# A change to a kernel

A Trainium2 kernel in raw Bass. Each change is traced through the code before it is run; then its result is given, and at the end why.

## The inputs

From the reference program:

~~~python
D_MODEL = 1024
BATCH = 1
SEQ = 256
DEPTH = 2
CTX_LEN = 256
GRID_W = 64
EPS = 1e-6
MLA_HEADS = 4
MLA_Q_RANK = 256
MLA_KV_RANK = 128
MLA_NOPE = 64
MLA_ROPE = 32
MLA_V = 64
ROPE_BASE = 10000.0
Q_BLOCK = 128
NA_HEADS = 4
NA_DIM = 64
NA_KR = 8
NA_KC = 16
ML_HEADS = 4
ML_QK = 64
ML_V = 128
ML_CHUNK = 128
N_EXPERTS = 16
D_EXPERT = 1024
EC_FACTOR = 2
MLA_W = MLA_HEADS * MLA_V
NA_W = NA_HEADS * NA_DIM
ML_W = ML_HEADS * ML_V
IN_SIZES = (MLA_Q_RANK, MLA_KV_RANK, MLA_ROPE,
            NA_W, NA_W, NA_W,
            ML_HEADS * ML_QK, ML_HEADS * ML_QK, ML_W, ML_W, 4 * ML_HEADS,
            3 * D_MODEL)
D_IN = sum(IN_SIZES)
kernel_name = 'hybrid_mla_natten_mlstm_ecmoe_diffusion'
_drawn_inputs = setup_inputs
def setup_inputs(seed: int = 0) -> dict:
    key = jax.random.key(seed)
    ks = iter(jax.random.split(key, 32))
    nrm = lambda shape, scale: jax.random.normal(next(ks), shape, jnp.float32) * scale
    L, D = DEPTH, D_MODEL
    f_bias = jnp.linspace(3.0, 6.0, ML_HEADS)
    gate_base = jnp.concatenate([jnp.zeros(ML_HEADS), f_bias, jnp.zeros(ML_HEADS), f_bias])
    return {
        'x': nrm((BATCH, SEQ, D), 1.0),
        'c': nrm((BATCH, D), 1.0),
        'ctx': nrm((BATCH, CTX_LEN, D), 1.0),
        'c_ctx': nrm((D,), 1.0),
        'w_mod': nrm((L, D, 6 * D), 0.5 * D ** -0.5),
        'b_mod': nrm((L, 6 * D), 0.02),
        'g_pre1': 1.0 + nrm((L, D), 0.02),
        'g_post1': 1.0 + nrm((L, D), 0.02),
        'g_pre2': 1.0 + nrm((L, D), 0.02),
        'g_post2': 1.0 + nrm((L, D), 0.02),
        'w_in': nrm((L, D, D_IN), D ** -0.5),
        'g_q': 1.0 + nrm((L, MLA_Q_RANK), 0.02),
        'g_kv': 1.0 + nrm((L, MLA_KV_RANK), 0.02),
        'w_uq': nrm((L, MLA_Q_RANK, MLA_HEADS, MLA_NOPE + MLA_ROPE), MLA_Q_RANK ** -0.5),
        'w_ukv': nrm((L, MLA_KV_RANK, MLA_HEADS, MLA_NOPE + MLA_V), MLA_KV_RANK ** -0.5),
        'rpb': nrm((L, NA_HEADS, 2 * NA_KR - 1, 2 * NA_KC - 1), 0.1),
        'b_ml_gates': gate_base + nrm((L, 4 * ML_HEADS), 0.1),
        'g_ml': 1.0 + nrm((L, ML_W), 0.02),
        'w_br_mla': nrm((L, MLA_W, D), MLA_W ** -0.5),
        'w_br_na': nrm((L, NA_W, D), NA_W ** -0.5),
        'w_br_ml': nrm((L, ML_W, D), ML_W ** -0.5),
        'w_out': nrm((L, D, D), D ** -0.5),
        'w_router': nrm((L, D, N_EXPERTS), D ** -0.5),
        'w_e1': nrm((L, N_EXPERTS, D, D_EXPERT), D ** -0.5),
        'w_e3': nrm((L, N_EXPERTS, D, D_EXPERT), D ** -0.5),
        'w_e2': nrm((L, N_EXPERTS, D_EXPERT, D), D_EXPERT ** -0.5),
    }
def setup_inputs(seed=0):
    import zlib
    import numpy as np
    out = dict(_drawn_inputs(seed))
    spreads = {}
    factors = {'g_post2': 3.091, 'g_q': 7.716, 'g_kv': 2.715, 'rpb': 5.281}
    for name, (base, spread) in spreads.items():
        noise = np.random.default_rng([zlib.crc32(name.encode()), seed]).standard_normal(out[name].shape)
        drawn = base * np.exp(spread * noise) if base else spread * noise
        out[name] = jnp.asarray(drawn.astype(out[name].dtype))
    for name, factor in factors.items():
        out[name] = (out[name] * factor).astype(out[name].dtype)
    return out
~~~

## The kernel

This version passes the check below. Parts that the changes do not touch are left out, as marked.

~~~python
from contextlib import ExitStack
import numpy as np
import concourse.bass as bass
from concourse import mybir
F32 = mybir.dt.float32
ALU = mybir.AluOpType
ACT = mybir.ActivationFunctionType
AX = mybir.AxisListType
P = 128
D = 1024
KD = D // P
CTX = 256
SEQ = 256
T = CTX + SEQ
# ... lines 15 to 25 left out
N_EXP = 16
# ... lines 27 to 29 left out
SLOT = 2048
BLK = SLOT // KD
# ... lines 32 to 34 left out
def rope_table():
    t = np.arange(SEQ)
# ... lines 37 to 40 left out
    cos = np.repeat(np.cos(ang)[:, None], 2, 1).reshape(ROPE, SEQ)
    sin = np.stack([-np.sin(ang), np.sin(ang)], 1).reshape(ROPE, SEQ)
# ... lines 43 to 51 left out
        self.ns = len(self.streams)
# ... lines 53 to 59 left out
LAYER0 = dict(
    params_mg=16, params=64, wgp_ready=1, wuqr_ready=1, v_ones=1, rel_loaded=16 * 2 * HEADS, rel_ready=1,
# ... lines 62 to 68 left out
    x_post1=4, x_post2=4, logit_parts=2, lgT_ready=2, logits=2, logits_used=4, lg_shift=1, lg_exp=1, choice_ready=2, choice_tr=2,
    hot_ready=16, rows_scaled=16, weighted=4, gathered=16, gt_tr=4, gt_ready=4, xs_lat=8, xs_ctx=8, silu=N_EXP,
    hid_ready=N_EXP, hid_tr=N_EXP, hidT_ready=N_EXP, y_taken=N_EXP + 1, y_parts=1,
    scattered=32, ya_added=25, post2_squared=5,
)
def before(name, l):
    return LAYER0[name] * l
# ... lines 76 to 113 left out
def _assign_banks():
    turn = 0
    for i, name in enumerate(FIRST_PROJECTIONS + (ORDERS[0] + ORDERS[1])[len(FIRST_PROJECTIONS):]):
        if i < len(FIRST_PROJECTIONS):
            b = (4, 7, 0, 1, 2, 3)[i]
        elif i >= len(PROJECTIONS) and name in ("mk0", "mk1"):
            b = 4 + 2 * int(name[2])
        elif i == len(PROJECTIONS):
            b = 5
        elif name[:2] in ("nq", "nk", "nv"):
            b = 7
        else:
            b = turn % 4
            turn += 1
        same = [i for i, c in enumerate(PROJECTION_BANK) if c == b]
        BANK_USED_BY.append(same[-1] if same else None)
        PROJECTION_BANK.append(b)
_assign_banks()
def pj_index(l, name):
    if l == 0 and name in FIRST_PROJECTIONS:
        return FIRST_PROJECTIONS.index(name)
    return l * len(PROJECTIONS) + ORDERS[l].index(name)
GROUPS = N_EXP // GROUP
EXPERT_LOADS = []
for _e in range(N_EXP + 1):
    if _e < N_EXP:
        EXPERT_LOADS += [(_e, m, q) for m in range(2) for q in range(4)]
    if _e:
        EXPERT_LOADS += [(_e - 1, 2, q) for q in range(4)]
BASE = []
_n = 0
# ... lines 145 to 155 stand in the diff
    for l in range(2):
        spare = [None] * len(ring_loads(l)) + [SPARE[l].get(j) for j in range(len(EXPERT_LOADS))]
        for name in spare:
            slot = name
            if name is None:
                slot, turn = turn % SLOTS, turn + 1
            count[slot] = count.get(slot, 0) + 1
            PREVIOUS.append(last.get(slot))
            last[slot] = len(SLOT_OF)
            SLOT_OF.append(slot)
            USE.append(count[slot])
_assign_slots()
EARLY_ORDER = ("P1", "P2", "P6", "P5", "P7", "P3", "P4")
LATE_ORDER = ("P1", "P2", "P5", "P6", "P3", "P4", "P7")
EARLY, BLOCKS = 4, 13
L_TOKENS = (T, SEQ)
def gate_block(l, n):
    n -= 1
    return BASE[l] + ring_loads(l).index(("in", l, C_BG + n % 3 * D + n // 3 * BLK if n >= 0 else C_MO + BLK, BLK))
def order_of(n):
    return EARLY_ORDER if n < EARLY else LATE_ORDER
def product_done(l, n, name):
    return before("products", l) + 7 * n + 1 + order_of(n).index(name)
def added_before(l, n):
    return before("gate_added", l) + (3 * n if n <= EARLY else 3 * EARLY + 4 * (n - EARLY))
def copied_before(l, n):
    return before("part_copied", l) + 4 * n + (2 if n >= EARLY else 0)
def product_banks(n):
    if n < EARLY:
# ... lines 185 to 196 left out
def max_load(layer, u):
    return BASE[layer] + ring_loads(layer).index(("max", layer, u // 4))
def issue_order(l):
# ... lines 200 to 203 left out
    ring = [e for e in experts if e[1] not in SPARE[l]]
    if l == 0:
        mods = [(("mod4", l, k), None) for k in range(KD)]
        order += mods[:4] + [(("gate1", l), None)] + ring[:3] + mods[4:] + pick(SPARE_ORDER[0]) + ring[3:7] + pick(SPARE_ORDER[1]) + ring[7:]
        return order
    return order[:-4] + pick(SPARE_ORDER[2][:3]) + order[-4:] + [(("gate1", l), None)] + pick(SPARE_ORDER[2][3:]) + ring[:3] + pick(SPARE_ORDER[3]) + \
        ring[3:7] + pick(SPARE_ORDER[4]) + ring[7:]
def expert_load(l, e, m, q):
    return BASE[l] + len(ring_loads(l)) + EXPERT_LOADS.index((e, m, q))
def backbone(nc, x, c, ctx, c_ctx, w_mod, b_mod, g_pre1, g_post1, g_pre2, g_post2, w_in, g_q, g_kv, w_uq, w_ukv,
             rpb, b_ml_gates, g_ml, w_br_mla, w_br_na, w_br_ml, w_out, w_router, w_e1, w_e3, w_e2, rope, out):
    with ExitStack() as stack:
# ... lines 216 to 218 left out
        def sem(name):
            if name not in sems:
                sems[name] = stack.enter_context(nc.semaphore(name))
            return sems[name]
        layers = [Layer(0), Layer(1)]
        X = sb("X", 4, D)
        ring = sb("ring", SLOTS, SLOT)
        held = sb("held", SLOT)
# ... lines 227 to 233 left out
        mixer_consts = sb("mixer_consts", 2176)
        mask_f = mixer_consts[:, 0:512]
        mask_b = mixer_consts[:, 512:1152]
        wukv = mixer_consts[:, 1152:1664].rearrange("p (a n) -> p a n", a=2)
        rope_t = mixer_consts[:, 1664:2176].rearrange("p (a n) -> p a n", a=2)
# ... lines 239 to 245 left out
        vrow = sb("vrow", P)
        vcol = sb("vcol", 32)
        cT = sb("cT", KD, 32)
# ... lines 249 to 256 left out
        arena = sb("arena", ARENA)
        def view(at, *dims):
            n = int(np.prod(dims))
            assert at + n <= ARENA, (at, dims)
            v = arena[:, at:at + n]
            if len(dims) == 1:
                return v
            names = "abcde"[:len(dims)]
            return v.rearrange(f"p ({' '.join(names)}) -> p {' '.join(names)}",
                               **{k: d for k, d in zip(names, dims)})
# ... lines 267 to 269 left out
        first_mq = view(16400, SLOT)
        ctx_acc = X[:, 0:2, :].rearrange("p a d -> p (a d)")
        first_acc = [[view(4096, SLOT), view(6144, SLOT)], [None, ctx_acc]]
# ... lines 273 to 279 left out
        hml = view(12304, 4, HEADS, ML_V)
        E = [view(14352 + 2048 * b, 4, T) for b in range(2)]
        rI, rF, rA, rS, rG = (view(18448 + 512 * b, T) for b in range(5))
        rM = rA
        R3 = view(21008, 3, T)
        gcol = view(22544, 4, 64)
        enm = view(22800, 4, 64)
        xn1 = view(12304, 4, D)
        junk1 = view(19968, D)
        cq = view(10240, 2, T)
        ckv = view(11264, T)
        sq = view(21520, 3, T)
        rs2 = [view(11776, T), view(23056, T)]
        qT = view(12304, HEADS, T)
        kT = view(16400, HEADS, T)
        vM = view(22544, 4, HEADS * 64)
        krt = view(9728, 2, SEQ)
        kr_a, kr_b = (krt[64:96, b, :] for b in range(2))
        qrt = view(21520, HEADS, SEQ)
        nq = view(18448, 2, T)
        nk = view(19472, 2, T)
        nv = view(20496, 4, HEADS * 64)
        early = [view(at, T) for at in (10240, 10752, 11264, 11776, 21520, 22032, 22544, 23568)]
        BT = view(8192, HEADS, 6, GRID_W)
        Pa = [view(14352 + 512 * b, T) for b in range(2)]
        PT = [view(15376 + 512 * b, T) for b in range(2)]
        branches = [view(12304 + 4096 * b, SLOT).rearrange("p (k n) -> p k n", k=KD) for b in range(2)]
        merged = view(8192, KD, T)
        mod_acc = [view(20992, SLOT), view(18448, SLOT)]
# ... lines 309 to 315 stand in the diff
                [view(8192 + 1024 * b, KD, GROUP, 32) for b in range(2)]]
        Yg = view(12288, 2, D)
        Ya = view(14336, 4, D)
        sghs, hids, hidTs = ([view(18432 + 512 * b, 512), view(18432 + 256 * b, 256)] for b in range(3))
# ... lines 320 to 334 stand in the diff
        def token_quarters(l):
            n = L_TOKENS[l] // 2
            return [hT[:, 4 * kh:4 * kh + 4, T - L_TOKENS[l] + n * th:T - L_TOKENS[l] + n * th + n] for th in range(2) for kh in range(2)]
        def token_sums_of(l):
            if l:
                return [hT[:, 4 * kh:4 * kh + 4, P * th:P * th + P] for th in range(2) for kh in range(2)]
            A21 = token_quarters(0)[2]
            return [v.rearrange("p (k t) -> p k t", k=4) for v in (held[:, 0:1024], held[:, 1024:2048], wuq_flat)] + [A21]
        def weight_sums_of(l, n):
            if l:
                return [mT[:, :, 0:P], mT[:, :, P:2 * P], view(6144, 4, T)[:, :, 0:P]]
            places = mixer_consts[:, 1152:1664], view(9728 if n < EARLY else 23056, 512), mod_tmp
            return [v.rearrange("p (k n) -> p k n", k=4) for v in places]
        sg_m = [view(14352 + 512 * b, T) for b in range(4)]
        def quarters(w):
            v = w.rearrange("p (k n) -> p k n", k=KD)
            return [v[:, 4 * kh:4 * kh + 4, P * fh:P * fh + P] for kh in range(2) for fh in range(2)]
        ps = stack.enter_context(nc.psum_tensor("ps", [P, 8, 512], F32))
        COL_C, COL_GQ, COL_GKV, COL_GML = 0, 16, 20, 22
        def mod_col(l, vec, k, s):
            return modT[:, l, vec // 2, k % 4, 2 * (vec % 2) + k // 4, s:s + 1]
        SH1, SC1, GT1, SH2, SC2, GT2 = range(6)
        spare_slots = {"held": held[:, :], **{f"mix{i}": view(SLOT * i, SLOT) for i in range(4)},
                       "ctx_rows": X[:, 0:2, :].rearrange("p a d -> p (a d)"), "mixer_consts": mixer_consts[:, 0:SLOT],
                       "old_rows": shared[:, 1024:3072], "params": shared[:, 3072:5120],
                       "ya0": view(14336, SLOT), "ya1": view(16384, SLOT), "yg": view(12288, SLOT),
# ... lines 361 to 366 stand in the diff
        maxima = nc.dram_tensor("maxima", [2, 2 * HEADS, T], F32)
        gates1 = nc.dram_tensor("gates1", [2, 2, D], F32)
        used = sem("weights_used")
        small = sem("small_loaded")
        block = stack.enter_context(nc.Block())
        @block.sync
        def _(sp):
            for s, src in ((1, x), (0, ctx)):
                sp.dma_start(X[:, 2 * s:2 * s + 2, :], src.rearrange("a (c p) d -> p (a c) d", p=P)).then_inc(sem("x_loaded"), 16)
            sp.dma_start(vrow[0:8, :], c.rearrange("a (k p) -> (a k) p", p=P)).then_inc(small, 16)
            sp.dma_start(vrow[8:16, :], c_ctx.rearrange("(k p) -> k p", p=P)).then_inc(small, 16)
            sp.dma_start(vrow[16:20, :], g_q.rearrange("l (k p) -> (l k) p", p=P)).then_inc(small, 16)
            sp.dma_start(vrow[20:22, :], g_kv).then_inc(small, 16)
# ... lines 380 to 386 stand in the diff
                elif name == "held":
                    if l:
                        sp.wait_ge(used, expert_load(0, *EXPERT_LOADS[120]) + 1)
                    else:
                        sp.wait_ge(sem("mg_branch"), 24)
                elif name == "ctx_rows":
                    sp.wait_ge(sem("h1_tr"), 2 * 2)
                    sp.wait_ge(sem("mod_summed"), 5)
                elif name == "mixer_consts" and l == 0:
                    sp.wait_ge(sem("mg_branch"), 24)
                elif name == "mixer_consts":
                    sp.wait_ge(sem("roped"), before("roped", l) + 1)
                    sp.wait_ge(sem("proj_ready"), pj_index(l, "v3") + 1)
                elif name == "old_rows":
                    sp.wait_ge(sem("mod_tr"), 6 if l else 4)
                    if l == 0:
                        sp.wait_ge(sem("mod_row"), 5)
                elif name == "params":
                    sp.wait_ge(sem("logit_parts"), before("logit_parts", l) + 2)
                elif name == "ya0":
                    if l:
                        sp.wait_ge(sem("merged"), before("merged", l) + KD)
                    else:
                        sp.wait_ge(sem("x_post1"), 2)
                elif name in ("ya1", "gains"):
                    sp.wait_ge(sem("x_post1"), before("x_post1", l) + layers[l].nt)
                elif name == "yg":
                    sp.wait_ge(sem("n2_rstd"), before("n2_rstd", l) + layers[l].nt)
                    sp.wait_ge(sem("mod_summed"), 4)
                elif name == "xst1":
# ... lines 417 to 419 left out
            def load(n, dst, src):
                if isinstance(SLOT_OF[n], str):
                    spare_free(0 if n < BASE[1] else 1, SLOT_OF[n])
                elif PREVIOUS[n] is not None:
                    sp.wait_ge(used, PREVIOUS[n] + 1)
                sp.dma_start(dst, src).then_inc(landed(n), 16)
            for l in range(2):
                n_ring, n_expert = BASE[l], BASE[l] + len(ring_loads(l))
                for (kind, lw, *a), j in issue_order(l):
                    if kind == "mod4":
# ... lines 430 to 433 left out
                        sp.dma_start(spare_slots[f"mix{a[0] % 4}"], w_mod[1, a[0] * P:(a[0] + 1) * P, g * SLOT:(g + 1) * SLOT])\
                            .then_inc(sem(f"weights_landed_mix{a[0] % 4}"), 16)
                        continue
                    if kind == "gate1":
# ... lines 438 to 440 left out
                        for s in layers[l].streams:
                            sp.dma_start(G1[:, s, :], gates1[l, s:s + 1, :].to_broadcast([P, D])).then_inc(sem(f"gate1_landed_{s}"), 16)
# ... lines 443 to 472 left out
                    elif kind == "modcols":
                        q, k = lw, a[0]
                        if q == 1 and k == 0:
                            for w, col in ((first_mq, C_MQ), (held, C_MK)):
# ... lines 477 to 480 left out
                    elif kind == "mod":
                        load(n, w_slot(n), w_mod[lw, a[1] * P:(a[1] + 1) * P, a[0] * SLOT:(a[0] + 1) * SLOT])
                    elif kind == "in":
                        load(n, w_slot(n)[:, 0:KD * a[1]].rearrange("p (k n) -> p k n", k=KD),
                             w_in[lw, :, a[0]:a[0] + a[1]].rearrange("(k p) n -> p k n", p=P))
                    elif kind == "out":
# ... lines 487 to 494 left out
                sp.wait_ge(sem("x_post2"), before("x_post2", 1) + n_out + 1)
# ... lines 496 to 498 left out
        def _(pool):
# ... lines 500 to 504 left out
            def params(l):
# ... lines 506 to 509 left out
            def params_mla(l):
                for k in range(2):
                    pool.dma_start(wuq[:, k, :, 0:QK], w_uq[l, k * P:(k + 1) * P, :, :]).then_inc(sem("params"), 16)
            def params_mla_kv(l):
                for part in range(2):
                    pool.dma_start(wukv[:, part, :].rearrange("p (h e) -> p h e", h=HEADS),
                                   w_ukv[l, :, :, 64 * part:64 * part + 64]).then_inc(sem("params"), 16)
# ... lines 517 to 523 left out
            def params_again():
# ... lines 525 to 528 left out
                params(1)
# ... lines 530 to 540 left out
            def mod_rows_load(o):
# ... lines 542 to 544 left out
                gains = {0: (None, g_pre1), 1: (g_post1, None), 2: (g_pre2, g_post2)}[g]
                for half, src in enumerate(gains):
                    if src is None:
                        own(pool.memset(g_row[64 * half:64 * half + 64, :], 1.0))
                for r in range(2):
# ... lines 550 to 562 left out
                    for half, src in enumerate(gains):
# ... lines 564 to 595 left out
            pool.memset(cT[:, :, :], 0.0)
# ... lines 597 to 602 left out
            params(0)
# ... lines 604 to 610 left out
                    pool.wait_ge(sem("x_post2"), 4)
# ... lines 612 to 618 left out
            def rope_weights(l):
                pool.wait_ge(sem("params"), before("params", l) + 64)
# ... lines 621 to 627 left out
                    pool.wait_ge(sem("x_post2"), 4)
# ... lines 629 to 728 left out
            for l, L in enumerate(layers):
# ... lines 730 to 732 left out
                for g in range(GROUPS):
# ... lines 734 to 736 left out
                    for si in range(L.ns):
                        for c2 in range(2):
                            g_ = aff[:, c2 * L.ns + si, GROUP * g:GROUP * (g + 1)].rearrange("p (e j) -> p e j", j=1)
                            own(pool.tensor_tensor(Sgs[l][:, si, c2, :].rearrange("p (e j) -> p e j", e=GROUP),
                                                   hots[l][:, si, c2, :].rearrange("p (e j) -> p e j", e=GROUP),
# ... lines 742 to 754 left out
        def _(pe):
# ... lines 756 to 772 left out
            def first_mod(q, k):
                w = next_slot()[:, 0:D].rearrange("p (j n) -> p j n", j=4)
                for j in range(4):
                    mm = pe.matmul(ps[32 * j:32 * j + 32, 5 + q, 0:256], cT[:, k, :], w[:, j, :], start=k == 0, stop=k == KD - 1,
# ... lines 777 to 857 left out
            for l, L in enumerate(layers):
                tq = L.tq
                if l == 0:
                    pe.wait_ge(sem("ident_ready"), 1)
                    pe.wait_ge(sem("vrow_ready"), 1)
                    transpose(ps[:, 7, 0:30], vrow[0:30, :], 30).then_inc(sem("vrow_tr"), 1)
# ... lines 864 to 903 left out
                def first_rows(k, names):
                    for name in names:
                        w, col = (first_mq, C_MQ) if name[:2] == "mq" else (held, C_MK)
# ... lines 907 to 1055 left out
                pe.matmul(ps[96:128, PROJECTION_BANK[i], 0:SEQ], sum4_turned[:, :], kr_parts[:, CTX:T], start=True, stop=True)\
# ... lines 1057 to 1119 left out
                def gate_matmul(n, p, k, w):
# ... lines 1121 to 1129 left out
                    if k == 0:
                        sums, tokens = before("weight_sums", l) + 4 * n, before("token_sums", l)
                        copied, added = copied_before(l, n), added_before(l, n)
                        if name == "P1":
                            if 0 < n < EARLY:
                                pe.wait_ge(sem("gate_added"), added)
                            elif n >= EARLY + 2:
                                pe.wait_ge(sem("gate_added"), added_before(l, n - 1))
                        elif name == "P2":
                            if n and n != EARLY:
                                pe.wait_ge(sem("part_copied"), copied)
                        elif name == "P6":
# ... lines 1142 to 1144 left out
                        elif name == "P5":
# ... lines 1146 to 1148 left out
                            elif n > EARLY:
                                pe.wait_ge(sem("gate_added"), added - 2)
                        elif name == "P7":
# ... lines 1152 to 1154 left out
                        elif name == "P3":
# ... lines 1156 to 1177 left out
                for i in range(nu + 2):
# ... lines 1179 to 1183 left out
                    if i < nu:
                        if i < nu // 2:
                            score(i)
                        elif i % 2 == 0:
# ... lines 1188 to 1326 left out
                for c2 in range(2):
                    mm = transpose(ps[0:R, 2, c2 * P:(c2 + 1) * P],
                                   aff[:, c2 * L.ns:(c2 + 1) * L.ns, :].rearrange("p s e -> p (s e)"), P)
                mm.then_inc(sem("choice_tr"), 1)
# ... lines 1331 to 1334 left out
                mm.then_inc(sem("choice_tr"), 1)
# ... lines 1336 to 1338 left out
                def gather(g, pieces):
                    pe.wait_ge(sem("rows_scaled"), before("rows_scaled", l) + 2 * L.ns * (g + 1))
                    if g >= 2:
                        pe.wait_ge(sem("ya_added"), before("ya_added", l) + 1 + NB_ * (g - 1))
                    for b, si in pieces:
                        s = L.streams[si]
                        if l == 0 and g == 0 and s:
                            pe.wait_ge(sem("mod_row"), 5)
                        for i in range(4):
                            k = 4 * b + i
                            for c2 in range(2):
                                mm = pe.matmul(ps[:, 4 + 2 * s + b, i * P:(i + 1) * P], X[:, 2 * s + c2, paired(k)],
                                               Srs[l][:, si, c2, :], start=c2 == 0, stop=c2 == 1)
                        mm.then_inc(sem("gathered"), 1)
                def turn_gates(g):
                    pe.wait_ge(sem("weighted"), before("weighted", l) + g + 1)
                    if g == GROUPS - 1:
                        pe.wait_ge(sem("g2_taken"), before("g2_taken", l) + 2 * L.ns)
                    last = 2 * min(g + 2, GROUPS)
                    pe.wait_ge(sem("xs_lat"), before("xs_lat", l) + last)
                    if L.ns == 2:
                        pe.wait_ge(sem("xs_ctx"), before("xs_ctx", l) + last)
                    for si in range(L.ns):
                        for c2 in range(2):
                            mm = transpose(ps[:, 4, (2 * si + c2) * P:(2 * si + c2 + 1) * P],
                                           Sgs[l][:, si, c2, :], P)
                    mm.then_inc(sem("gt_tr"), 1)
                def scatter(g):
                    pe.wait_ge(sem("y_taken"), before("y_taken", l) + (g + 1) * GROUP)
                    pe.wait_ge(sem("gt_ready"), before("gt_ready", l) + g + 1)
                    pe.wait_ge(sem("ya_added"), before("ya_added", l) + 1 + NB_ * g)
                    for o in range(NB_):
# ... lines 1371 to 1377 stand in the diff
                        si, c2, half = o // 4, (o // 2) % 2, o % 2
                        mm = pe.matmul(ps[:, final_bank(L, o), :], ident[:, :],
                                       Ya[:, 2 * L.streams[si] + c2, half * 512:(half + 1) * 512],
                                       start=True, stop=False, skip_group_check=True)
                def last_scatter():
                    for o in range(NB_):
                        si, c2, half = o // 4, (o // 2) % 2, o % 2
                        if o < 2:
                            pe.wait_ge(sem("y_taken"), before("y_taken", l) + N_EXP + half)
# ... lines 1387 to 1393 stand in the diff
                        if e % GROUP == 0 and m == 0:
                            x_at = 2 * (e // GROUP) + q // 2 + 1
                            pe.wait_ge(sem("xs_lat"), before("xs_lat", l) + x_at)
                            if L.ns == 2:
                                pe.wait_ge(sem("xs_ctx"), before("xs_ctx", l) + x_at)
                        w = next_slot().rearrange("p (k n) -> p k n", k=2)
                        if q == 0 and e:
                            if m == 0:
                                pe.wait_ge(sem("silu"), before("silu", l) + e)
                            else:
                                pe.wait_ge(sem("hid_ready"), before("hid_ready", l) + e)
                        for k in range(2):
                            kk = 2 * q + k
                            for j in range(NT):
                                mm = pe.matmul(ps[M * j:M * j + M, m, 0:NW], XSTs[l][e // GROUP % 2][:, kk, e % GROUP, 0:M],
                                               w[:, k, j * NW:(j + 1) * NW], start=kk == 0, stop=kk == KD - 1)
                        mm.then_inc(used, 1)
                        if l == 0 and e == 0 and m == 0 and q == 0:
                            gather(0, gather_pieces(L, 0)[3:4])
                        if l and e >= N_EXP - 2 and q < 3:
                            keep_warm(2, m)
                def turn_units(e):
                    pe.wait_ge(sem("hid_ready"), before("hid_ready", l) + e + 1)
                    for b in range(nb):
                        mm = transpose(ps[:, 2, b * P:(b + 1) * P], hids[l][:, paired(b)], P)
                    mm.then_inc(sem("hid_tr"), 1)
                def expert_out(e):
                    if e == N_EXP - 1 and L.ns == 2:
                        sums_into_banks((4, 5))
# ... lines 1423 to 1442 left out
                for e in range(N_EXP + 1):
# ... lines 1444 to 1462 left out
                    if e == N_EXP - 1:
                        pe.wait_ge(sem("gt_ready"), before("gt_ready", l) + GROUPS)
# ... lines 1465 to 1480 left out
        def _(act):
# ... lines 1482 to 1484 left out
                ins.then_inc(sem("act_own"), 1)
                act.wait_ge(sem("act_own"), done[0])
            def copy(o, i):
                return act.activation(o, i, ACT.Copy)
# ... lines 1489 to 1493 left out
            def mod_cols(o):
# ... lines 1495 to 1497 left out
                copy(modT[:, l, g, :, :, :], src).then_inc(sem("mod_col"), 1)
            def norm_stat(which, t, junk):
                own(act.activation(junk, X[:, t, :], ACT.Square, accum_out=stat[:, t:t + 1]))
                rstd(stat[:, t:t + 1], stat[:, t:t + 1], D).then_inc(sem(f"n{which}_rstd"), 1)
# ... lines 1502 to 1521 left out
            act.activation(vrow[0:16, :], vrow[0:16, :], ACT.Silu).then_inc(sem("vrow_ready"), 1)
            act.wait_ge(sem("vrow_tr"), 1)
            act.wait_ge(sem("consts_ready"), 1)
            own(copy(vcol[:, 0:30], ps[:, 7, 0:30]))
            for s, at in ((1, 0), (0, 8)):
                ins = copy(cT[:, :, s:s + 1], vcol[:, at:at + 8].rearrange("p (k a) -> p k a", a=1))
            ins.then_inc(sem("vcol_ready"), 1)
            exp_ln()
            for l, L in enumerate(layers):
                tq, nt = L.tq, L.nt
                if l == 0:
                    act.wait_ge(sem("x_loaded"), 32)
                    for t in range(4):
                        norm_stat(1, t, junk1)
                    for t in range(2, 4):
                        for b in range(2):
                            act.wait_ge(sem("n1_tr"), 2 * t + b + 1)
                            copy(hT[:, 4 * b:4 * b + 4, t * P:(t + 1) * P],
                                 ps[:, 2 * (t % 2) + b, :].rearrange("p (k n) -> p k n", k=4)).then_inc(sem("raw_lat"), 1)
                    act.wait_ge(sem("raw_ctx"), 4)
                    for q in range(2):
                        act.wait_ge(sem(FIRST_DONE[q] + "mod_tr"), 1)
                        for b in range(2):
                            src = ps[:, 7, P * b:P * b + P].rearrange("p (v h r) -> p v h r", v=2, h=2)[:, :, :, 0:2]
                            ins = copy(modT[:, 0, 0, b:4:2, q:4:2, :].rearrange("p h v r -> p v h r"), src)
# ... lines 1547 to 1578 left out
                def rows_turned_taken():
                    act.wait_ge(sem("rows_tr"), before("rows_tr", l) + 1)
                    copy(gcol, ps[:, 4, 0:256].rearrange("p (t r) -> p t r", t=4))
# ... lines 1582 to 1591 left out
                for u in range(len(L.pairs)):
# ... lines 1593 to 1600 left out
                    elif u < 4:
# ... lines 1602 to 1605 left out
                act.wait_ge(sem("act_own"), done[0])
# ... lines 1607 to 1614 left out
                copy(ckv, b)
                took(act.activation(sq[:, 2, :], b, ACT.Square))
                took_plain(kr_parts, bank(l, "kr_parts"))
                for c2 in range(2):
                    b = bank(l, f"cq{c2}")
                    copy(cq[:, c2, tq], b[:, tq])
                    took(act.activation(sq[:, c2, tq], b[:, tq], ACT.Square))
                b = bank(l, "kr")
                copy(kT[64:96, :, 0:CTX], b[64:96, 0:CTX].rearrange("p (a t) -> p a t", a=1).to_broadcast([32, HEADS, CTX]))
                copy(kr_a, b[64:96, CTX:T])
                took(copy(kr_b, b[96:128, 0:SEQ]))
# ... lines 1626 to 1637 left out
                for hp in range(HEADS // 2):
                    b = bank(l, f"k{hp}")
                    copy(kT[0:64, 2 * hp, :], b[0:64, :])
# ... lines 1641 to 1646 left out
                def pt_copy(i):
# ... lines 1648 to 1651 left out
                    copy(PT[i % 2][:, 0:n_], ps[:, 2 + i % 2, 0:n_]).then_inc(sem("attn_pt"), 1)
                half1, half2 = (slice(L.t0 + L_TOKENS[l] // 2 * i, L.t0 + L_TOKENS[l] // 2 * (i + 1)) for i in range(2))
                def part_copy(n, name, g0, g1):
# ... lines 1655 to 1660 left out
                    copy(dst, src).then_inc(sem("part_copied"), 1)
# ... lines 1662 to 1678 left out
                for u in range(24):
# ... lines 1680 to 1687 left out
                    elif u % 2 == 0:
# ... lines 1689 to 1703 left out
                def gate2_taken(G):
                    for si, s in enumerate(L.streams):
                        for half in range(2):
                            act.wait_ge(sem("g2_ready"), before("g2_ready", l) + 2 * si + half + 1)
                            copy(G[:, s, 512 * half:512 * half + 512], ps[:, 4 + 2 * si + half, :]).then_inc(sem("g2_taken"), 1)
# ... lines 1709 to 1712 left out
                for j, t in enumerate(L.chunks):
                    for nb in range(4):
                        if j and nb == 3:
                            act.wait_ge(sem("x_post1"), before("x_post1", l) + j)
                            norm_stat(2, L.chunks[j - 1], junk_y)
# ... lines 1718 to 1726 left out
                def rows_turned(j):
                    act.wait_ge(sem("xt_lo"), before("xt_lo", l) + j + 1)
                    copy(XTs[l][:, L.chunks[j], 0:4, :], ps[:, turned_bank(L, j), :].rearrange("p (k t) -> p k t", k=4))\
                        .then_inc(sem("xt_act"), 1)
                    if l == 0 and j == 0:
                        act.wait_ge(sem("xt_hi"), 1)
                        copy(XTs[0][:, 0, 4:KD, :], ps[:, turned_bank(L, 0) + 1, :].rearrange("p (k t) -> p k t", k=4))\
                            .then_inc(sem("xt_act"), 1)
                for j in range(nt):
                    rows_turned(j)
                tl = L.chunks[-1]
                act.wait_ge(sem("x_post1"), before("x_post1", l) + nt)
                own(act.activation(junk_y, X[:, tl, :], ACT.Square, accum_out=stat[:, tl:tl + 1]))
                rstd(stat[:, tl:tl + 1], stat[:, tl:tl + 1], D).then_inc(sem("n2_rstd"), 1)
                act.wait_ge(sem("lg_shift"), before("lg_shift", l) + 1)
                act.activation(lg[:, 0:2 * L.ns, :], lg[:, 0:2 * L.ns, :], ACT.Exp).then_inc(sem("lg_exp"), 1)
                act.preload_act_table(ACT.Silu)
                NW = L.NW
                def scale_rows(g):
                    for si, s in enumerate(L.streams):
                        for c2 in range(2):
                            n = 2 * L.ns * g + 2 * si + c2
                            act.wait_ge(sem("hot_ready"), before("hot_ready", l) + n + 1)
                            if g and si == 0 and c2 == 0:
                                act.wait_ge(sem("gathered"), before("gathered", l) + 2 * L.ns * g)
                            t = 2 * s + c2
                            act.activation(Srs[l][:, si, c2, :], hots[l][:, si, c2, :], ACT.Identity, scale=stat[:, t:t + 1])\
                                .then_inc(sem("rows_scaled"), 1)
                def gathered_ctx(g):
                    for k in range(KD):
                        b, i = divmod(k, 4)
                        if i == 0:
                            act.wait_ge(sem("gathered"), gathered_by(L, g, b, 0))
                        ins = act.activation(XSTs[l][g % 2][:, k, :, 0:CAP],
                                             ps[:, 4 + b, i * P:(i + 1) * P].rearrange("p (e j) -> p e j", e=GROUP),
                                             ACT.Identity, bias=mod_col(l, SH2, k, 0), scale=mod_col(l, SC2, k, 0))
                        if i == 3:
# ... lines 1764 to 1770 stand in the diff
                for e in range(N_EXP + 1):
                    if e < N_EXP:
                        act.wait_ge(used, expert_load(l, e, 0, 3) + 1)
                        if e:
                            act.wait_ge(sem("hid_ready"), before("hid_ready", l) + e)
                        act.activation(sghs[l][:, 0:NW], ps[:, 0, 0:NW], ACT.Silu).then_inc(sem("silu"), 1)
                    if e:
                        act.wait_ge(sem("hid_tr"), before("hid_tr", l) + e)
                        copy(hidTs[l][:, 0:NW], ps[:, 2, 0:NW]).then_inc(sem("hidT_ready"), 1)
                    if e == N_EXP:
                        exp_ln()
                        for j in (1, 3):
                            if j * CAP // L.M < L.NT - 1:
                                act.wait_ge(sem("y_parts"), before("y_parts", l) + j * CAP // L.M + 1)
                            else:
                                act.wait_ge(used, expert_load(l, N_EXP - 1, 2, 3) + 1)
                            si, at = y_piece(L, j)
                            copy(Yg[3 * CAP:4 * CAP, si, at:at + NW], ps[j * CAP:(j + 1) * CAP, 1 if l else 3, 0:NW])\
                                .then_inc(sem("y_half"), 1)
                    g, at = divmod(e, GROUP)
                    if e == N_EXP - 2:
                        gate2_taken(G2s[l])
                        gates_turned(GROUPS - 1)
                    if at == 1 and g + 1 < GROUPS:
                        scale_rows(g + 1)
                    if at == 2 and g + 1 < GROUPS and L.ns == 2:
                        gathered_ctx(g + 1)
                    if at == 3 and g + 1 < GROUPS:
                        gates_turned(g)
                        if l == 0 and g == 0:
                            mod_cols(4)
                def post_last(j):
                    act.wait_ge(sem("scattered"), before("scattered", l) + 4 * L.ns * (GROUPS - 1) + 2 * (j + 1))
                    b = final_bank(L, 2 * j)
                    at = stat[:, 40 + L.chunks[j]:41 + L.chunks[j]]
                    act.activation(junk2, ps[:, b:b + 2, :].rearrange("p b n -> p (b n)"), ACT.Square, accum_out=at)\
                        .then_inc(sem("post2_squared"), 1)
                    act.wait_ge(sem("post2_squared"), 2 + j)
                    rstd(at, at, D).then_inc(sem("post2_rstd"), 1)
                def post_halves(j):
                    t = L.chunks[j]
                    at, part = stat[:, 40 + t:41 + t], stat[:, 48 + j:49 + j]
                    for half in range(2):
                        act.wait_ge(sem("scattered"), before("scattered", l) + 4 * L.ns * (GROUPS - 1) + 2 * j + half + 1)
                        act.activation(junk2[:, half * 512:half * 512 + 512], ps[:, final_bank(L, 2 * j + half), :], ACT.Square,
                                       accum_out=at if half else part).then_inc(sem("post2_squared"), 1)
                        act.wait_ge(sem("post2_squared"), before("post2_squared", l) + 2 * j + half + 1)
                        if half == 0:
                            own(act.activation(part, part, ACT.Identity, bias=eps_t[:, 0:1], scale=1.0 / D))
                    own(act.activation(at, at, ACT.Ln, bias=part, scale=1.0 / D))
# ... lines 1821 to 1827 stand in the diff
                    stat_next(0)
                    stat_next(1)
                    post_last(2)
                    h1_bank(1, 1)
                    post_last(3)
                    stat_next(2)
                    stat_next(3)
                else:
                    for j in range(2):
                        post_halves(j)
        @block.vector
        def _(dve):
            done = [0]
            def own(ins):
                done[0] += 1
                ins.then_inc(sem("dve_own"), 1)
                dve.wait_ge(sem("dve_own"), done[0])
            def first_mod_row(q):
                cols = slice(256 * q, 256 * q + 256)
                dve.wait_ge(used, KD * q + KD)
                dve.wait_ge(sem("mod_rows_ready"), 1)
                own(dve.tensor_tensor(mod_tmp[:, cols], ps[:, 5 + q, 0:256], b_row[:, cols], ALU.add))
                dve.scalar_tensor_tensor(out=mod_tmp[:, cols], in0=mod_tmp[:, cols], scalar=one_add[:, 0:1], in1=g_row[:, cols],
                                         op0=ALU.add, op1=ALU.mult).then_inc(sem(FIRST_DONE[q] + "mod_row"), 1)
            def mod_row(o):
                l, g = MOD_GROUPS[o]
                dst = mod_tmp[:, :] if g == 0 else gate_row(l, g)
                dve.wait_ge(sem("mod_summed"), o)
                dve.wait_ge(sem("mod_rows_ready"), o + 1)
# ... lines 1857 to 1859 left out
            def mod_part(o, k):
                lw = 1 if o == 5 else 0
                n = BASE[lw] + ring_loads(lw).index(("mod", *MOD_GROUPS[o], k))
# ... lines 1863 to 1869 left out
                for s in mod_streams(o):
                    if k:
                        ins = dve.scalar_tensor_tensor(out=acc[s], in0=w_slot(n), scalar=cT[:, k, s:s + 1], in1=acc[s],
                                                       op0=ALU.mult, op1=ALU.add)
                    else:
                        ins = dve.tensor_scalar(acc[s], w_slot(n), cT[:, k, s:s + 1], None, ALU.mult)
                ins.then_inc(sem("mod_part"), 1)
            def mod4_part(k):
                s_ = f"mix{k % 4}"
# ... lines 1879 to 1881 left out
                for j in range(4):
                    cols = slice(512 * j, 512 * j + 512)
                    if k:
                        ins = dve.scalar_tensor_tensor(out=mod4_acc[j], in0=w[:, cols], scalar=cT[:, k, 1:2], in1=mod4_acc[j],
                                                       op0=ALU.mult, op1=ALU.add)
                    else:
                        ins = dve.tensor_scalar(mod4_acc[j], w[:, cols], cT[:, k, 1:2], None, ALU.mult)
# ... lines 1889 to 1904 left out
            for l, L in enumerate(layers):
# ... lines 1906 to 1969 left out
                def weigh(u):
                    h, d = L.pairs[u]
                    dve.wait_ge(sem("sc_ready"), before("sc_ready", l) + h + 1)
                    for s in range(4):
# ... lines 1974 to 1977 left out
                        elif s < 2:
# ... lines 1979 to 2039 left out
                def heads(a):
                    return a.rearrange("p (a t) -> p a t", a=1).to_broadcast([32, HEADS, SEQ])
# ... lines 2042 to 2099 left out
                for i in range(nu + 3):
# ... lines 2101 to 2104 left out
                    elif i < nu and i % 2 == 0:
# ... lines 2106 to 2161 left out
                def post1(j, t):
# ... lines 2163 to 2165 left out
                    for nb in range(4):
# ... lines 2167 to 2176 left out
                        dve.tensor_tensor(Ym[:, t, cols], ps[:, o % 6, 0:BLK], G1[:, s, cols], ALU.mult).then_inc(sem("wo_taken"), 1)
# ... lines 2178 to 2191 left out
                lgs, af = lg[:, 0:2 * ns, :], aff[:, 0:2 * ns, :]
# ... lines 2193 to 2225 left out
                dve.wait_ge(sem("choice_tr"), before("choice_tr", l) + 1)
                for r in range(CAP // 8):
                    left = wk[r % 2][0:R, :] if r else ps[0:R, 2, 0:SEQ]
# ... lines 2229 to 2231 left out
                own(dve.tensor_tensor_scan(out=affT[0:R, :], data0=ones[0:R, 0:1].to_broadcast([R, SEQ]), data1=msk[0:R, :],
                                           initial=0.0, op0=ALU.mult, op1=ALU.add))
                dve.tensor_tensor(csum[0:R, :], affT[0:R, :], msk[0:R, :], ALU.mult).then_inc(sem("choice_ready"), 1)
                dve.wait_ge(sem("choice_tr"), before("choice_tr", l) + 2)
                ranks = ps[:, 3, 0:64].rearrange("p (c r) -> p c r", c=2)
                io = iota[:, :].rearrange("p (a j) -> p a j", a=1).to_broadcast([P, GROUP, CAP])
                def one_hot(g):
# ... lines 2239 to 2241 left out
                    for si in range(ns):
                        for c2 in range(2):
                            at = si * N_EXP + GROUP * g
                            pm = (pmT if g else ranks)[:, c2, at:at + GROUP].rearrange("p (e j) -> p e j", j=1).to_broadcast([P, GROUP, CAP])
                            dve.tensor_tensor(hots[l][:, si, c2, :].rearrange("p (e j) -> p e j", e=GROUP), io, pm, ALU.is_equal)\
                                .then_inc(sem("hot_ready"), 1)
                one_hot(0)
                own(dve.tensor_copy(pmT[:, :, 0:R], ranks[:, :, 0:R]))
# ... lines 2250 to 2266 left out
                        dve.wait_ge(sem("scattered"), before("scattered", l) + g * NB_ + (o + 1))
                        dve.tensor_tensor(y, y, ps[:, 4 + o % 4, :], ALU.add).then_inc(sem("ya_added"), 1)
                gathered_lat(0)
                for e in range(N_EXP + 1):
# ... lines 2271 to 2282 left out
                    if e == N_EXP:
                        for j in (0, 2):
# ... lines 2285 to 2289 left out
                            dve.tensor_copy(Yg[3 * CAP:4 * CAP, si, at:at + NW], ps[j * CAP:(j + 1) * CAP, 1 if l else 3, 0:NW])\
                                .then_inc(sem("y_taken"), 1)
                    elif e:
                        ee = (e - 1) % GROUP
                        dve.wait_ge(used, expert_load(l, e - 1, 2, 3) + 1)
                        for j in range(4):
                            si, at = y_piece(L, j)
                            ins = dve.tensor_copy(Yg[ee * CAP:(ee + 1) * CAP, si, at:at + NW],
                                                  ps[j * CAP:(j + 1) * CAP, 3, 0:NW])
                        ins.then_inc(sem("y_taken"), 1)
                def scaled(j):
# ... lines 2301 to 2304 left out
                    b = final_bank(L, 2 * j)
                    own(dve.tensor_tensor(Ya[:, t, :], ps[:, b:b + 2, :].rearrange("p b n -> p (b n)"), G2s[l][:, t // 2, :], ALU.mult))
                def scaled_halves(j):
# ... lines 2308 to 2310 left out
                    for half in range(2):
                        dve.wait_ge(sem("post2_squared"), before("post2_squared", l) + 2 * j + half + 1)
                        cols = slice(half * 512, half * 512 + 512)
                        own(dve.tensor_tensor(Ya[:, t, cols], ps[:, final_bank(L, 2 * j + half), :], G2s[l][:, t // 2, cols], ALU.mult))
# ... lines 2315 to 2319 left out
                                                 op0=ALU.mult, op1=ALU.add).then_inc(sem("x_post2"), 1)
# ... lines 2321 to 2348 left out
def final_bank(L, o):
    si, c2, half = o // 4, (o // 2) % 2, o % 2
    return (post_bank(2 * si + c2) if L.ns == 2 else 4 + 2 * c2) + half
# ... lines 2352 to 2377 left out
def kernel(**inputs):
# ... lines 2379 to 2391 left out
    args.append(nc.dram_tensor("out_0_dram", (1, SEQ, D), _mybir.dt.from_np(_np.dtype("float32")), kind="ExternalOutput").ap())
# ... lines 2393 to 2395 left out
~~~

## The check

Each version is built for the chip and then run in the instruction-level simulator with its race detector on. The run must end, and the outputs must be finite and agree with the reference within bounds. A version can fail by a data race, a semaphore race, a deadlock, NaN or inf, wrong values, a read of memory that it has not written, or a refusal by the build. The simulator fills memory that was never written with NaN and refuses most reads of bytes that still belong to an earlier tile. The race detector takes semaphore waits and drains, with what follows from them, as order. Queue order serves between TensorE's matmuls and transposes, except in the row-tile case below; on another engine it does not order a compute instruction's write after an earlier compute instruction's read, whatever the distance. It also counts as data races, when nothing orders them, two engines on one PSUM bank and 32-partition quadrant, reads included; two matmuls from different row tiles of one tiling mode into one bank and quadrant; and two Pool instructions in which different Q7 cores both read or both write the same 16 partitions, the cores being counted from each operand's start partition. A wait on an engine's compute instruction covers its earlier compute instructions. Most reads of SBUF or PSUM bytes last written under another tensor's name are refused, padding included.

## Change 1, to the kernel above

~~~diff
--- before.py
+++ after.py
@@ -145,11 +145,11 @@
 for _l in range(2):
     BASE.append(_n)
     _n += len(ring_loads(_l)) + len(EXPERT_LOADS)
-SPARE = [{14: "yg", 17: "xst1", 20: "ya0", 23: "ya1", 56: "mix0", 72: "mix1", 88: "mix2", 104: "mix3", 120: "held", 136: "mixer_consts",
+SPARE = [{3: "gains", 26: "ctx_rows", 14: "yg", 17: "xst1", 20: "ya0", 23: "ya1", 56: "mix0", 72: "mix1", 88: "mix2", 104: "mix3", 120: "held", 136: "mixer_consts",
           40: "old_rows", 152: "params"},
          {2: "ctx_rows", 5: "mixer_consts", 8: "old_rows", 11: "ya0", 14: "mix0", 17: "yg", 20: "mix1", 23: "mix2",
-          26: "mix3", 29: "merged_end", 32: "ya1", 35: "gains", 38: "held", 41: "params"}]
-SPARE_ORDER = [[120, 56, 72, 88, 104, 20, 136], [23, 14, 17, 152, 40], [2, 5, 38, 8, 11], [14, 20, 23, 26], [29, 32, 17, 35, 41]]
+          26: "mix3", 29: "merged_end", 32: "ya1", 35: "gains", 38: "held", 41: "params", 44: "xst1"}]
+SPARE_ORDER = [[120, 56, 72, 88, 104, 20, 136], [23, 3, 14, 17, 152, 40, 26], [2, 5, 38, 8, 11], [14, 20, 23, 26], [29, 32, 17, 35, 41, 44]]
 SLOT_OF, PREVIOUS, USE = [], [], []
 def _assign_slots():
     turn, last, count = 0, {}, {f"mix{i}": 2 for i in range(4)}
@@ -309,7 +309,7 @@
         Ym = view(14336, 4, D)
         G1 = view(18432, 2, D)
         junk_y = view(12288, D)
-        hots, Srs, Sgs = ([view(19968 + 512 * b, 2, 2, P), view(19200 + 256 * b, 1, 2, P)] for b in range(3))
+        hots, Srs, Sgs = ([view(20480 + 512 * b, 2, 2, P), view(19200 + 256 * b, 1, 2, P)] for b in range(3))
         mod4_acc = [view(at, 512) for at in (13312, 13824, 21504, 22912)]
         XTs = [view(8192, 4, KD, P), view(6144, 4, KD, P)]
         XSTs = [[view(8192 + 2048 * b, KD, GROUP, 64) for b in range(2)],
@@ -320,15 +320,16 @@
         G2s = [view(8192, 2, D), view(7168, 2, D)]
         junk2 = view(18432, D)
         diag = view(19456, 4, P)
-        aff = view(22016, 4, N_EXP)
+        router_place = view(22016, SLOT)
+        aff = vrow[:, 0:64].rearrange("p (a e) -> p a e", a=4)
         lg = view(22080, 4, N_EXP)
         affT = view(22144, SEQ)
         lgT = view(22400, T)
         wk = [view(22400 + 256 * b, SEQ) for b in range(2)]
-        GT = view(22400, 2, SEQ)
+        GTs = [view(19968, 2, SEQ), cT.rearrange("p (s k) e -> p s (k e)", s=1)]
         msk = view(22912, SEQ)
         csum = view(23168, SEQ)
-        pmT = view(23424, 2, 32)
+        pmT = vrow[:, 64:128].rearrange("p (c r) -> p c r", c=2)
         shl = view(23488, 2, N_EXP)
         wrs = wuq_flat[:, 0:512].rearrange("p (s k e) -> p s k e", s=2, k=KD)
         wsh = wuq_flat[:, 512:768].rearrange("p (s k e) -> p s k e", s=2, k=KD)
@@ -361,6 +362,10 @@
                        "xst1": view(10240, SLOT), "merged_end": view(10240, SLOT), "gains": view(19968, SLOT)}
         def w_slot(n):
             s = SLOT_OF[n]
+            if (n >= BASE[1], s) in ((False, "ctx_rows"), (True, "xst1")):
+                return router_place
+            if (n >= BASE[1], s) == (False, "gains"):
+                return G1.rearrange("p s d -> p (s d)")
             return spare_slots[s] if isinstance(s, str) else ring[:, s, :]
         def landed(n):
             return sem(f"weights_landed_{SLOT_OF[n]}")
@@ -380,7 +385,9 @@
             sp.dma_start(vrow[22:30, :], g_ml.rearrange("l (k p) -> (l k) p", p=P)).then_inc(small, 16)
             sp.dma_start(rope_t[64:96, :, :], rope).then_inc(small, 16)
             def spare_free(l, name):
-                if name[:3] == "mix" and name[3:].isdigit():
+                if (l, name) in ((0, "ctx_rows"), (1, "xst1")):
+                    sp.wait_ge(sem("choice_tr"), before("choice_tr", l) + 2)
+                elif name[:3] == "mix" and name[3:].isdigit():
                     sp.wait_ge(sem("mg_branch"), before("mg_branch", l) + 24)
                     if l == 0:
                         sp.wait_ge(sem("mod_part"), 3 * KD + 4 + int(name[3:]) + 1)
@@ -1371,7 +1378,7 @@
                         si, c2, half = o // 4, (o // 2) % 2, o % 2
                         if o >= 4:
                             pe.wait_ge(sem("ya_added"), before("ya_added", l) + NB_ * g + (o - 4 + 2))
-                        pe.matmul(ps[:, 4 + o % 4, :], GT[:, si, c2 * P:(c2 + 1) * P], Yg[:, si, half * 512:(half + 1) * 512],
+                        pe.matmul(ps[:, 4 + o % 4, :], GTs[l][:, si, c2 * P:(c2 + 1) * P], Yg[:, si, half * 512:(half + 1) * 512],
                                   start=True, stop=True).then_inc(sem("scattered"), 1)
                 def sums_into_banks(os):
                     for o in os:
@@ -1387,7 +1394,7 @@
                             pe.wait_ge(sem("y_half"), 2 * l + half + 1)
                         if o == 7:
                             sums_into_banks((7,))
-                        pe.matmul(ps[:, final_bank(L, o), :], GT[:, si, c2 * P:(c2 + 1) * P], Yg[:, si, half * 512:(half + 1) * 512],
+                        pe.matmul(ps[:, final_bank(L, o), :], GTs[l][:, si, c2 * P:(c2 + 1) * P], Yg[:, si, half * 512:(half + 1) * 512],
                                   start=False, stop=True, skip_group_check=True).then_inc(sem("scattered"), 1)
                 def expert_in(e, m):
                     for q in range(4):
@@ -1764,7 +1771,7 @@
                             ins.then_inc(sem("xs_ctx"), 1)
                 def gates_turned(g):
                     act.wait_ge(sem("gt_tr"), before("gt_tr", l) + g + 1)
-                    copy(GT[:, 0:L.ns, :], ps[:, 4, 0:256 * L.ns].rearrange("p (s t) -> p s t", s=L.ns)).then_inc(sem("gt_ready"), 1)
+                    copy(GTs[l][:, 0:L.ns, :], ps[:, 4, 0:256 * L.ns].rearrange("p (s t) -> p s t", s=L.ns)).then_inc(sem("gt_ready"), 1)
                 scale_rows(0)
                 if L.ns == 2:
                     gathered_ctx(0)
@@ -1821,7 +1828,7 @@
                     act.activation(at, at, ACT.Exp, scale=-0.5).then_inc(sem("post2_rstd"), 1)
                 def stat_next(t):
                     act.wait_ge(sem("x_post2"), t + 1)
-                    norm_stat(1, t, junk1)
+                    norm_stat(1, t, junk2)
                 if l == 0:
                     post_halves(0)
                     post_last(1)
~~~

### Trace

1. Hunks in order.
 - SPARE: layer 0 gains expert loads 3 ("gains") and 26 ("ctx_rows"); layer 1 gains 44 ("xst1"). SPARE_ORDER issues them.
 - `hots, Srs, Sgs` of layer 0 move from 19968, 20480, 20992 to 20480, 20992, 21504.
 - New `router_place` is 22016..24064. `aff` and `pmT` move to the halves of `vrow`. `GT` becomes `GTs`: layer 0 at 19968..20480, layer 1 over `cT`.
 - `w_slot` maps (0, ctx_rows) and (1, xst1) to `router_place`, and (0, gains) to `G1`, 18432..20480.
 - `spare_free` waits on `choice_tr` for the two router places.
 - Both scatters and `gates_turned` use `GTs[l]`.
 - `stat_next` writes `junk2` (18432..19456) instead of `junk1` (19968..20992).

2. Load indices. `EXPERT_LOADS` has 8 entries for e=0, then 12 per e. Index 3 is (0,0,3). Index 26 is in 20..31 (e=2): (2,1,2). Index 44 opens e=4: (4,0,0).

3. Load 3 onto `G1`. The wait is `x_post1 >= 0 + 4`, since (0, "gains") reaches the branch `name in ("ya1", "gains")`. The last printed reader of G1 is DVE, `dve.tensor_tensor(Ym..., G1[:, s, cols], ALU.mult)`, ahead of x_post1 for its chunk. The gate1 DMA writes have to have landed before DVE reads them, so they are ordered too.
 Does anything write 18432..20480 before PE reads load 3? `sghs[0]` is 18432..18944, and its first writer waits `used >= expert_load(0,0,0,3) + 1`, exactly the matmuls of load 3. `hids[0]` (18944..19456) and `hidTs[0]` (19456..19968) follow silu and hid_tr. `GTs[0]` is first written at e=3 after `gt_tr`, a PE instruction. Closed by the `used` wait. `diag` (19456..19968) has its users left out; it already shares bytes with hidTs[0] and G1. Its name and place fit the layer transition, but nothing printed settles it.

4. Load 26 on 22016..24064. The places below are lg 22080, affT 22144, lgT/wk 22400..22912, msk 22912..23168, csum 23168..23424, shl 23488..23520.
 `choice_tr` rises twice per layer, matching the constant 2. The second increment is on the transpose after `choice_ready`, which DVE attaches to the csum product. So at 2, PE has read csum, and DVE's earlier uses of affT, msk, wk and lg lie before `choice_ready`. ACT's Exp on lg precedes DVE's use of it.
 Does anything live on? pmT was the late reader here and is now in vrow; aff, read by Pool for all groups, is also out; GT is out. hots end at 22016, exactly where the place begins. Closed.
 The weight sums at 23056 and early[7] at 23568..24080 belong to the mixer. The latter also shows the arena reaches at least 24080, above 24064.

5. Load 44, layer 1. `before("choice_tr", 1) + 2` is 4, the second increment of layer 1. The layer 1 "gains" load covers 19968..22016 and stops where this place starts. hots/Srs/Sgs of layer 1 are 19200..19968. No overlap.

6. Landing semaphores. ctx_rows: USE 1 in layer 0, 2 in layer 1. gains: 1 then 2. xst1: 1 then 2. Can the second DMA's increments meet the first wait? Layer 1 ctx_rows waits `h1_tr >= 4`, layer 1 gains waits layer 1's x_post1, and xst1 waits choice_tr 4. All follow PE work after layer 0's experts, so PE has passed the first waits. Each slot has one DMA in flight, as the Trainium skill's DMA page asks of a shared semaphore. Closed.

7. Deadlock on the SP queue. Layer 0 order: ring[:3] = 0,1,2; mods; first pick; ring[3:7] = 4,5,6,7; pick 23, 3, 14, 17, 152, 40, 26; then ring[7:] from 8. PE needs 0,1,2,3 first, and all are issued before the wait of 26 is met. Does choice_tr 2 depend on any expert load? It needs aff, the top-k and two transposes, and `expert_in` needs `xs_lat`, which comes after one-hots. So 26 blocks SP only until routing ends. Load 40 waits mod_row 5; mod groups through 4 come from earlier loads, while group 5 uses `lw = 1` and is not needed. Layer 1's 44 comes last in its pick, likewise waiting on routing only. The ring rotation is recomputed by `_assign_slots`; ring issue order stays increasing. No cycle.

8. Moved Sgs[0] at 21504..22016 equals mod4_acc[2]. Could Pool overwrite it before PE sums it? Pool reads hots, so it follows `hot_ready`. DVE writes that after its msk, and msk at 22912 shares bytes with mod4_acc[3], so that sum had to be over before msk. The four parts form one group's row, and `yg` over mod4_acc[0..1] waits `mod_summed >= 4`. The sum's own line is left out. The msk overlap supports the order; Pool inherits it through DVE. Srs[0] takes the old Sgs place, hots[0] the old Srs place.

9. `aff` in `vrow`. vrow is [128,128]; aff takes 64 columns as 4x16, pmT 64 as 2x32. Early uses are the DMAs, Silu, and PE's transpose with `vrow_tr`; `vcol_ready` and everything later hang on it. DVE writes aff on all partitions before the transposes read it. pmT writes `[:, :, 0:R]`, R=32 then 16; one_hot reads `si*N_EXP + 4g .. +4`, at most 32 or 16. Every read column is written. Layer 1's aff write follows layer 0's Pool reads through `weighted`, PE and x_post2.

10. `GTs[0]`. Writer: ACT after `gt_tr`; readers: scatter and last_scatter. At the layer's end, could ACT overwrite it? `stat_next(0)` waits only x_post2 1 while later last_scatter matmuls may still read 19968..20480. junk1 would hit it; the change moves that write to junk2, 18432..19456, disjoint. junk2 itself: post_halves and post_last each wait `post2_squared` after their write, and norm_stat's write is under `own`, so ACT's overlapping writes are ordered. hids and sghs are dead there. Layer 1's nq and rI at 18448 depend on projections that need n1_rstd, after junk2's write. Closed.

11. `GTs[1]` over `cT`. cT is [P,8,32], 256 words; "p (s k) e -> p s (k e)" with s=1 gives [P,1,256], what `GTs[l][:, 0:1, :]` and `c2*P` slices need. cT's last reader is DVE's mod_part(5), whose sum layer 1's ctx_rows load waits for (`mod_summed, 5`). That load (2) feeds expert 0, and ACT first writes GTs[1] at e=3. Closed. `cT.rearrange` is called on what `sb` returns, unsliced, where `iota[:, :].rearrange` slices first. `sb` is left out, so whether the build takes this is not printed. A view of contiguous dims is otherwise legal for PE's stationary operand and ACT's output.

12. Layer 1 reuse of G1 by the gate1 DMA (19456..20480) over GTs[0]: it is issued after layer 1's late weights, whose ring waits follow PE work beyond last_scatter. Closed as far as printed.

13. Weighing. No printed line shows a race, cycle or bad value. The riskiest new access is load 3 into G1 under sghs[0], closed by `act.wait_ge(used, expert_load(l, e, 0, 3) + 1)`. Left over are the unseen users of diag and the unsliced `cT.rearrange`. The forecast is that the version passes.

Verdict before the run: it passes the check (chance of passing: 80 in 100).

### Result

The version passed the check. It also gave the right result on a Trainium2 chip.

## Why change 1 passed

A near version failed with a data race:

~~~text
RaceCondition: Single-core race (core 0)
WRITE(arena) without proper synchronization with prior op READ(arena) which is PE instruction #2392, but this WRITE is only synchronized with PE instructions through #2390.
Prior Instruction I-5135 :  PE Matmult out=[dt.float32@ps_set+512:[[4096, 128], [1, 512]]] in=[dt.float32@arena_set+13824:[[24080, 128], [1, 512]], dt.float32@arena_set+20224:[[24080, 128], [1, 128]]] start_tensor_calc=False stop_tensor_calc=True tile_size=(128, 128) tile_position=(0, 0)  update:S[scattered]++1
[cut]
~~~

From that version to this one:

~~~diff
--- before.py
+++ after.py
@@ -1829,5 +1829,5 @@
                 def stat_next(t):
                     act.wait_ge(sem("x_post2"), t + 1)
-                    norm_stat(1, t, junk1)
+                    norm_stat(1, t, junk2)
                 if l == 0:
                     post_halves(0)
~~~

The weakest point was the new home of layer 0's gate matrix: `GTs[0]` is `view(19968, 2, SEQ)`, floats 19968 to 20479. `junk1` is `view(19968, D)`, up to 20991. At the end of layer 0, `stat_next(t)` waits only for `x_post2 >= t + 1`, while `last_scatter` may still be reading `GTs[0]` for later chunks.

The near version squared into `junk1` there. Its message names a PE read at arena+20224, which is 19968 + 256, the matrix with `si=1`, `c2=0`. The other operand, 13824 = 12288 + 1536, is `Yg` with `si=1`, `half=1`, so the matmul is `o=5`. The writer is cut off. It is likely the Square of `stat_next(0)` or `stat_next(1)`, since `post_last(1)` has waited for `scattered` only through `o=3`. That fits #2390 as `o=3` and #2392 as `o=5`.

`norm_stat(1, t, junk2)` writes 18432 to 19455, below the matrix. Earlier Squares into `junk2` are ordered by the `post2_squared` waits, and `norm_stat` by `own`. The deciding rule comes from the check and the message: a write needs a semaphore path from an earlier read on another engine. Before the change, `GT` at 22400 lay outside `junk1`.

The trace in hindsight. Step 10 decided it: it placed the late matmul reads at 19968 to 20479, saw that `x_post2` 1 does not cover them, and saw that `junk2` is disjoint. The near version's message bears this out.

One detail is false: step 4 says that `hots` end at 22016, but layer 0's `hots` end at 20992 and it is `Sgs` that ends at 22016, so its conclusion of no overlap still holds. Step 3 left `diag` open, step 8 leaned on an unseen sum of `mod4_acc`, step 12 on unseen gate lines, and step 11 did not know what `sb` returns. The pass shows that the build takes `cT.rearrange` and that the race detector finds nothing in the other places. Arena offsets reach 24080, which the message's row length confirms.

To carry over. When a long-lived matmul operand moves within a shared arena, list every scratch view over its new bytes, including throwaway Square outputs. For each, check that the writer's wait covers the operand's last matmul and not just an earlier chunk's.
